# A change to a kernel

A Trainium2 kernel in Tile. Each change is traced through the code before it is run; then its result is given, and at the end why.

## The inputs

From the reference program:

~~~python
D_MODEL = 1024
BATCH = 1
SEQ = 256
DEPTH = 1
ATT_HEADS = 8
ATT_KV_HEADS = 2
ATT_HEAD_DIM = 64
ATT_GROUP = ATT_HEADS // ATT_KV_HEADS
WINDOW = 128
BLOCK = 128
ML_HEADS = 4
ML_HEAD_DIM = 128
ML_CHUNK = 64
CONV_WIDTH = 4
MEM_LEN = 256
X_HEADS = 4
X_HEAD_DIM = 128
N_GROUPS = 4
EXPERTS_PER_GROUP = 8
N_EXPERTS = N_GROUPS * EXPERTS_PER_GROUP
TOP_K = 2
D_EXPERT = 512
MOE_BLOCK = 128
EPS = 1e-6
ATT_Q = ATT_HEADS * ATT_HEAD_DIM
ATT_KV = ATT_KV_HEADS * ATT_HEAD_DIM
ML_W = ML_HEADS * ML_HEAD_DIM
MIX_WIDTH = ATT_Q + ML_W
IN_SPLITS = [ATT_Q, ATT_KV, ATT_KV, 2 * ML_W, ML_W, ML_W, 2 * ML_HEADS]
IN_COLS = sum(IN_SPLITS)
IN_OFFSETS = [int(v) for v in np.cumsum(IN_SPLITS)[:-1]]
DEPTH_2 = 2
N_MIXERS = 4
D_FF = 2816
REL_BUCKETS = 32
REL_MAX_DIST = 2048
REL_HEADS = 8
A_HEADS = 8
A_HEAD_DIM = D_MODEL // A_HEADS
IDX_HEADS = 8
IDX_DIM = 64
TOPK_MAX = 256
Q_BLOCK = 128
A_IN = 3 * D_MODEL + IDX_HEADS * IDX_DIM + IDX_DIM + IDX_HEADS
B_CHUNK = 128
B_GROUPS = 8
def setup_inputs(seed=0):
    out = dict(first_inputs(seed))
    for name, value in second_inputs(seed + 1).items():
        if name != "x":
            out[name + "_2"] = value
    return out
def setup_inputs(seed=0):
    import zlib
    import numpy as np
    out = dict(_drawn_inputs(seed))
    spreads = {}
    factors = {'norm_cross': 8.0,
     'norm_mem': 4.162,
     'b_router_group': 16.131,
     'b_router_expert': 4.452,
     'b_b_in_2': 4.06,
     'b_ln_g_2': 3.416,
     'b_ln_b_2': 8.0,
     'norm_ffn': 3.106,
     'b_b_sp_2': 3.334}
    for name, (base, spread) in spreads.items():
        noise = np.random.default_rng([zlib.crc32(name.encode()), seed]).standard_normal(out[name].shape)
        drawn = base * np.exp(spread * noise) if base else spread * noise
        out[name] = __import__('jax').numpy.asarray(drawn.astype(out[name].dtype))
    for name, factor in factors.items():
        out[name] = (out[name] * factor).astype(out[name].dtype)
    return out
~~~

## The kernel

This version passes the check below. Parts that the changes do not touch are left out, as marked.

~~~python
import math
from contextlib import ExitStack
import numpy as np
import concourse.bass as bass
import concourse.tile as tile
from concourse import mybir
F32 = mybir.dt.float32
F32R = mybir.dt.float32r
I32 = mybir.dt.int32
AF = mybir.ActivationFunctionType
ALU = mybir.AluOpType
AX = mybir.AxisListType
PSUM = bass.MemoryType.PSUM
DRAM = bass.MemoryType.DRAM
P = 128
S = 256
NT = 2
D = 1024
KD = 8
DFF = 2816
EPS = 1e-6
NEG = -1.0e30
R_RAW = 4
R_MORE = 0
R_W = 3
WIDE = True
WIDE2 = True
FINE = 6
FINE_O = 2
NE = 32
DE = 512
CAP = 42
EPB = 3
NB = (NE + EPB - 1) // EPB
NSLOT = NB * P
REL_BUCKETS = 32
REL_MAX_DIST = 2048
VEC_ROWS = (("norm_mix", 8), ("norm_att_out", 4), ("norm_ml_out", 4), ("norm_cross", 8), ("norm_mem", 8),
            ("norm_ffn", 8), ("conv_b", 8), ("conv_w", 32), ("norm_g_2", 48), ("norm_final", 8))
VEC = {}
_r = 0
# ... lines 42 to 44 left out
NVEC = _r
# ... lines 46 to 49 left out
def layout(given):
    f = np.float32
    c = constants()
    vec = np.concatenate([given[n].reshape(-1, P) for n, _ in VEC_ROWS], 0)
    def rows(w):
        return w.reshape(KD, P, -1).transpose(1, 0, 2).reshape(P, -1)
    def wide(v):
        return np.broadcast_to(v.reshape(1, -1), (P, v.size))
    rw = np.concatenate([given["w_router_group"][0], given["w_router_expert"][0]], 1)
    one = {"ident": c["ident"], "vecT": vec.T, "bg": wide(given["b_gates"]),
           "sink": wide(given["att_sinks"]), "distm": c["distm"], "causal": c["causal"], "tri": c["tri"]}
    two = {"rw": rows(rw), "rb": wide(np.concatenate([given["b_router_group"][0], given["b_router_expert"][0]])),
           "base": c["base"], "m3": c["m3"], "g4": c["g4"], "g32": c["g32"]}
    out = {k: v for k, v in given.items() if k not in ("b_gates", "att_sinks", "b_router_group", "b_router_expert",
                                                       "w_router_group", "w_router_expert", "conv_w", "conv_b",
                                                       "norm_mix", "norm_att_out", "norm_ml_out", "norm_cross",
                                                       "norm_mem", "norm_ffn", "norm_g_2")}
    out["pack0"] = np.concatenate([one[n] for n, _ in PACK0], 1).astype(f)
    out["pack1"] = np.concatenate([one[n] for n, _ in PACK1], 1).astype(f)
# ... lines 69 to 98 left out
    large = np.minimum(large, REL_BUCKETS - 1)
    bucket = np.where(d < me, d, large)
    onehot = (np.arange(REL_BUCKETS)[:, None] == bucket[None, :]).astype(f)
    return {"ident": ident, "tri": np.concatenate([tri_inc, tri_str, tril], 1), "distm": distm, "causal": causal,
            "base": base, "m3": m3, "g4": g4, "g32": g32, "esel": esel.reshape(P, NB * NE), "rel": onehot}
def weight_plan(io, stages):
    plan, starts, experts = [], set(), set()
    def add(kk, n, *parts, pair=False):
        plan.append((kk, n, list(parts), pair))
    def a(w, *cols):
        for kp in range(2):
            rows = slice(kp * 512, kp * 512 + 512)
            o, parts = 0, []
            for c, n in cols:
                parts.append((w[rows, c:c + n], o, n))
                o += n
            add(4, o, *parts)
    def b(w, c, count):
        for i in range(count):
            add(KD, 256, (w[:, c + i * 256:c + i * 256 + 256], 0, 256))
    def o(w, K):
        starts.update(range(len(plan), len(plan) + FINE_O))
        for half in range(2):
            for k0 in range(0, K, 4):
                kk = min(4, K - k0)
                add(kk, 512, (w[k0 * P:(k0 + kk) * P, half * 512:half * 512 + 512], 0, 512))
    def ffn(i, j):
        w = io["ffn_w_in_2"][i, j]
        for c in range(0, DFF, 256):
            a(w, (c, 256), (DFF + c, 256))
        o(io["ffn_w_out_2"][i, j], DFF // P)
    for s in stages:
        starts.update(range(len(plan), len(plan) + FINE))
        if s == "mix":
            w = io["w_in"][0]
# ... lines 134 to 141 left out
            o(io["w_out"][0], KD)
        elif s == "cross":
            b(io["w_cq"][0], 0, 2)
            a(io["w_ckv"][0], (512, 512))
            o(io["w_co"][0], 4)
        elif s == "moe":
            first = len(plan)
            def down(e):
                for kp in range(2):
                    add(2, 1024, (io["w_e_down"][0, e][kp * 256:kp * 256 + 256], 0, 1024))
            for e in range(NE):
                a(io["w_e_gate"][0, e], (0, 512))
                a(io["w_e_up"][0, e], (0, 512))
                if e:
                    down(e - 1)
            down(NE - 1)
            experts.update(range(first, len(plan)))
        elif s == "ma":
            w = io["a_w_in_2"][0]
            add(KD, P, (w[:, 3584:3656], 0, 72), (w[:, 3528:3584], 72, 56))
            b(w, 3072, 2)
            b(w, 0, 8)
            a(w, (2048, 512))
# ... lines 165 to 173 left out
                if g:
                    wo = io["b_w_out_2"][0][(g - 1) * 384:g * 384]
                    for half in range(2):
                        add(3, 512, (wo[:, half * 512:half * 512 + 512], 0, 512))
        elif s in ("f00", "f01", "f10", "f11"):
            ffn(int(s[1]), int(s[2]))
    return plan, starts, experts
class Net:
    def __init__(self, ctx, tc, io, plan):
        self.tc, self.nc, self.io = tc, tc.nc, io
        nc = self.nc
        self.uid = 0
        self.rel = None
        self.nrm, self.nxt, self.after = None, None, None
        plan, self.starts, self.experts = plan
        self.plan, self.at, self.prepared, self.fetched, self.raws, self.done = plan, 0, 0, 0, {}, {}
        self.cp = ctx.enter_context(tc.tile_pool(name="cst", bufs=1))
        self.rawp, self.live = [ctx.enter_context(tc.tile_pool(name="raw", bufs=R_RAW))], [0, 0]
        self.whp = ctx.enter_context(tc.tile_pool(name="wh", bufs=R_W))
        self.wlp = ctx.enter_context(tc.tile_pool(name="wl", bufs=R_W))
        self.xtp = ctx.enter_context(tc.tile_pool(name="xt", bufs=1))
        self.sm = ctx.enter_context(tc.tile_pool(name="sm", bufs=2))
        self.ps = ctx.enter_context(tc.tile_pool(name="ps", bufs=2, space=PSUM))
        self.x = self.cp.tile([P, NT, D], F32, name="x")
        p0 = self.cp.tile([P, sum(w for _, w in PACK0)], F32, name="pack0")
        nc.scalar.dma_start(p0, io["pack0"])
        for t in range(NT):
            nc.sync.dma_start(self.x[:, t], io["x"][t * P:(t + 1) * P])
        while self.fetched < min(2, len(plan)):
            self.fetch(self.fetched)
            self.fetched += 1
        p1 = self.cp.tile([P, sum(w for _, w in PACK1)], F32, name="pack1")
        nc.sync.dma_start(p1, io["pack1"])
        p2 = self.cp.tile([P, sum(w for _, w in PACK2)], F32, name="pack2")
        nc.sync.dma_start(p2, io["pack2"])
        self.v = v = {}
        for pk, pt in ((PACK0, p0), (PACK1, p1), (PACK2, p2)):
            o = 0
            for name, w in pk:
                v[name] = pt[:, o:o + w]
                o += w
        self.ident, self.vecT, self.causal, self.distm = v["ident"], v["vecT"], v["causal"], v["distm"]
        self.sink, self.bg = v["sink"], v["bg"]
        self.tri = v["tri"].rearrange("p (a j) -> p a j", a=3)
        self.ones = self.cp.tile([P, P], F32, name="ones")
        nc.vector.memset(self.ones, 1.0)
    def g(self, name, off, k):
        c = VEC[name] + off + k
        return self.vecT[:, c:c + 1]
    def n(self, s):
        self.uid += 1
        return f"{s}{self.uid}"
    def acc(self):
        return self.ps.tile([P, 512], F32, name=self.n("acc"), tag="acc", bufs=4)
    def ptr(self):
        return self.ps.tile([P, 512], F32, name=self.n("ptr"), tag="tr", bufs=2)
    def pmi(self):
        return self.ps.tile([P, 512], F32, name=self.n("pmi"), tag="mi", bufs=2)
    def t(self, pool, shape, tag, bufs=1, dt=F32):
        return pool.tile(list(shape), dt, name=self.n(tag), tag=tag, bufs=bufs)
    def bcast(self, dst, row):
        self.nc.gpsimd.dma_start(dst, bass.AP(tensor=row.tensor, offset=row.offset,
                                              ap=[[0, P]] + [list(a) for a in row.ap]))
    def fetch(self, i):
        kk, n, parts, _ = self.plan[i]
        q = 0 if self.live[0] < R_RAW else 1
        self.live[q] += 1
        raw = self.rawp[q].tile([P, 2048], F32, name=self.n("raw"), tag="raw")
        r = raw[:, :kk * n].rearrange("p (k n) -> p k n", k=kk)
        for src, off, cols in parts:
            self.nc.sync.dma_start(r[:, :, off:off + cols], src.rearrange("(k p) n -> p k n", p=P))
        self.raws[i] = q, r
    def prepare(self, i):
        kk, n, _, pair = self.plan[i]
        q, raw = self.raws.pop(i)
        self.live[q] -= 1
        hi = self.whp.tile([P, 2048], F32R, name=self.n("wh"), tag="wh")
        lo = self.wlp.tile([P, 2048], F32R, name=self.n("wl"), tag="wl")
        h = hi[:, :kk * n].rearrange("p (k n) -> p k n", k=kk)
        l = lo[:, :kk * n].rearrange("p (k n) -> p k n", k=kk)
        if pair:
            for g in range(2):
                rv = raw[:, :, g * P:(g + 1) * P].rearrange("p k (j c) -> p k j c", j=2)
                hv = h.rearrange("p k (j g c) -> p k j g c", j=2, g=2)[:, :, :, g]
                lv = l.rearrange("p k (j g c) -> p k j g c", j=2, g=2)[:, :, :, g]
                self.nc.scalar.copy(hv, rv)
                self.nc.vector.tensor_tensor(lv, rv, hv.bitcast(F32), ALU.subtract)
        else:
            d = -(-kk // 4) if i in self.starts else kk
            for k in range(0, kk, d):
                ks = slice(k, min(k + d, kk))
                self.nc.scalar.copy(h[:, ks], raw[:, ks])
                self.nc.vector.tensor_tensor(l[:, ks], raw[:, ks], h[:, ks].bitcast(F32), ALU.subtract)
        self.done[i] = (h, l)
    def piece(self, kk, n, look=True):
        i = self.at
        self.at += 1
        assert self.plan[i][:2] == (kk, n), (i, self.plan[i][:2], kk, n)
        if look or i >= self.prepared:
            self.ahead(i)
        return self.done.pop(i)
    def ahead(self, i):
        while self.prepared <= min(i + R_W - 1, len(self.plan) - 1):
            self.fetch_more()
            self.prepare(self.prepared)
            self.prepared += 1
    def fetch_more(self):
        while self.fetched < len(self.plan):
            if self.live[0] == R_RAW and (len(self.rawp) == 1 or self.live[1] == R_MORE or
                                          self.fetched not in self.experts):
                break
            self.fetch(self.fetched)
            self.fetched += 1
    def mm3(self, ps, ah, al, bh, bl, start, stop):
        mm = self.nc.tensor.matmul
        mm(ps, ah, bh, start=start, stop=False)
        mm(ps, ah, bl, start=False, stop=False)
        mm(ps, al, bh, start=False, stop=stop)
    def split(self, hi, lo, src):
        self.nc.scalar.copy(hi, src)
        self.nc.vector.tensor_tensor(lo, src, hi.bitcast(F32), ALU.subtract)
    def rsqrt(self, v):
        nc = self.nc
        sh = list(v.shape)
        def tl(tag, dt=F32):
            return self.sm.tile(sh, dt, name=self.n(tag), tag=tag, bufs=2)
# ... lines 300 to 313 left out
        o = self.sm.tile(sh, F32, name=self.n("rs_o"), tag="rs_o", bufs=3)
        nc.vector.scalar_tensor_tensor(o, q, 1.5 * 0.375, y, op0=ALU.add, op1=ALU.mult)
        return o
    def stats(self, x, ss, col, w=512):
        for t in range(NT):
            junk = self.sm.tile([P, 512], F32, name=self.n("junk"), tag="junk", bufs=1)
            self.nc.scalar.activation(junk[:, :w], x[:, t], AF.Square, accum_out=ss[:, t, col:col + 1])
    def rstd(self, ss, n, ncol=2):
        nc = self.nc
        v = self.sm.tile([P, NT], F32, name=self.n("rv"), tag="rv", bufs=2)
        if ncol == 2:
            nc.vector.tensor_tensor(v, ss[:, :, 0], ss[:, :, 1], ALU.add)
            src = v
        else:
            src = ss[:, :, 0]
        nc.vector.tensor_scalar(v, src, 1.0 / n, EPS, op0=ALU.mult, op1=ALU.add)
        return self.rsqrt(v)
    def transp(self, src, k0, hi, lo, d0, nk, g=None, wide=False):
        nc = self.nc
        for k in range(nk):
            pt = (self.pmi if wide and k % 2 else self.ptr)()[:, :S]
            for t in range(NT):
                nc.tensor.transpose(pt[:, t * P:(t + 1) * P], src[:, t, (k0 + k) * P:(k0 + k + 1) * P], self.ident)
            if g is None:
                self.split(hi[:, d0 + k], lo[:, d0 + k], pt)
            else:
                gc = self.g(g[0], g[1], k) if isinstance(g, tuple) else g[:, k:k + 1]
                nc.scalar.activation(hi[:, d0 + k], pt, AF.Copy, scale=gc)
                nc.vector.scalar_tensor_tensor(lo[:, d0 + k], pt, gc, hi[:, d0 + k].bitcast(F32),
                                               op0=ALU.mult, op1=ALU.subtract)
    def xt(self, pool=None, bufs=1):
        pool = pool or self.xtp
        return (pool.tile([P, KD, S], F32R, name=self.n("xh"), tag="xh", bufs=bufs),
                pool.tile([P, KD, S], F32R, name=self.n("xl"), tag="xl", bufs=bufs))
    def b8(self, pool):
        return pool.tile([P, 2048], F32, name=self.n("b8"), tag="b8", bufs=4)
    def b4(self, pool, n=1024):
        return pool.tile([P, 1024], F32, name=self.n("b4"), tag="b4", bufs=8)[:, :n]
    def norm_half(self, half):
# ... lines 353 to 355 left out
        hi, lo, ss = self.nrm
        k0 = half * 4
        if name == "norm_ffn":
            xT = hi.bitcast(F32)
            for k in range(k0, k0 + 4):
                pt = self.ptr()[:, :S]
                for t in range(NT):
                    self.nc.tensor.transpose(pt[:, t * P:(t + 1) * P], self.x[:, t, k * P:(k + 1) * P], self.ident)
                if k % 2 == 0:
                    self.nc.scalar.activation(xT[:, k], pt, AF.Copy, scale=self.g(name, 0, k))
                else:
                    self.nc.vector.tensor_scalar(xT[:, k], pt, self.g(name, 0, k), None, op0=ALU.mult)
                if k == 0:
                    self.lp = self.pmi()[:36, :S]
                rw = self.v["rw"].rearrange("p (k n) -> p k n", k=KD)
                self.nc.tensor.matmul(self.lp, rw[:, k], xT[:, k], start=k == 0, stop=k == KD - 1)
        else:
            self.transp(self.x, k0, hi, lo, k0, 4, (name, off + k0), WIDE)
        if half == 1 and self.at == 0:
            self.ahead(0)
        for h in (0, 1) if half and self.at == 0 else () if self.at == 0 else (half,):
            self.stats(self.x[:, :, h * 512:h * 512 + 512], ss, h)
        if half == 1:
            self.nrm = (hi, lo, self.rstd(ss, D))
    def norm_T(self, name, off):
        if self.nrm is None:
            self.nxt = (name, off)
            for half in range(2):
                self.norm_half(half)
        assert self.nxt == (name, off)
        out, self.nrm, self.nxt = self.nrm, None, self.after
        return out
    def rows_of(self, pool, rstd):
        nc = self.nc
        dg = self.t(pool, [P, NT, P], "rdg")
        for t in range(NT):
            nc.vector.tensor_scalar(dg[:, t], self.ident, rstd[:, t:t + 1], None, op0=ALU.mult)
        pr = self.pmi()[:, :S]
        nc.tensor.matmul(pr, self.ones, dg.rearrange("p t s -> p (t s)"), start=True, stop=True)
        rB = self.t(pool, [P, S], "rB")
        nc.scalar.copy(rB, pr)
        return rB
    def norm2_start(self, pool, off):
        nc = self.nc
        gg = self.t(self.sm, [P, KD], "gg", 1)
        a, b = VEC["norm_final"], VEC["norm_g_2"] + off
        nc.vector.tensor_tensor(gg, self.vecT[:, a:a + KD], self.vecT[:, b:b + KD], ALU.mult)
        gb = self.t(pool, [P, D], "gb")
        self.bcast(gb, self.io["norm_final"])
        self.n2 = gg, gb, self.t(self.sm, [P, NT, 2], "ss", 2), self.t(self.sm, [P, NT, 2], "ss2", 1)
    def norm2_half(self, half):
        nc = self.nc
        gg, gb, s1, s2 = self.n2
        if half == 0:
            self.nrm = self.xt()
        hi, lo = self.nrm[:2]
        cs = slice(half * 512, half * 512 + 512)
        self.transp(self.x, half * 4, hi, lo, half * 4, 4, gg[:, half * 4:half * 4 + 4], WIDE2)
        self.stats(self.x[:, :, cs], s1, half)
        for t in range(NT):
            nc.vector.tensor_tensor(self.x[:, t, cs], self.x[:, t, cs], gb[:, cs], ALU.mult)
        self.stats(self.x[:, :, cs], s2, half)
        if half == 0:
            return
# ... lines 420 to 430 left out
    def norm2_T(self):
        (hi, lo, r), self.nrm, self.nxt = self.nrm, None, self.after
        for t in range(NT):
            for half in range(2):
                cs = slice(half * 512, half * 512 + 512)
                self.nc.vector.tensor_scalar(self.x[:, t, cs], self.x[:, t, cs], self.r1[:, t:t + 1], None,
                                             op0=ALU.mult)
        return hi, lo, r
    def projA(self, xt, n, evac, mid=None):
        acc = [self.acc() for _ in range(NT)]
        for kp in range(2):
# ... lines 442 to 452 left out
    def projB(self, xt, evac, n=256):
        wh, wl = self.piece(KD, n)
        for j in range(n // P):
            cs = slice(j * P, j * P + P)
            ps = self.acc()[:, :S]
            for k in range(KD):
                self.mm3(ps, wh[:, k, cs], wl[:, k, cs], xt[0][:, k], xt[1][:, k], k == 0, k == KD - 1)
            evac(j, ps)
    def outproj(self, hi, lo, K, scale, mid=None, end=None):
        nc = self.nc
        for half in range(2):
            cs = slice(half * 512, half * 512 + 512)
            acc = [self.acc() for _ in range(NT)]
            def step(k, t, wh, wl):
                tt = slice(t * P, t * P + P)
                self.mm3(acc[t], hi[:, k, tt], lo[:, k, tt], wh, wl, k == 0, k == K - 1)
            def add(t):
                nc.vector.scalar_tensor_tensor(self.x[:, t, cs], acc[t], scale, self.x[:, t, cs],
                                               op0=ALU.mult, op1=ALU.add)
# ... lines 472 to 499 left out
    def final_norm(self, pool, row, out):
# ... lines 501 to 505 left out
        def end(half, t):
            cs = slice(half * 512, half * 512 + 512)
            junk = self.sm.tile([P, 512], F32, name=self.n("junk"), tag="junk", bufs=1)
# ... lines 509 to 521 left out
    def ffn(self, off, i, j, first=False, dp=None, last=None):
        nc, io = self.nc, self.io
        hi, lo, rstd = self.norm2_T() if first else self.norm_T("norm_g_2", off)
        KF = DFF // P
        with self.tc.tile_pool(name=self.n("ffn"), bufs=1) as pool:
            hhi = self.t(pool, [P, KF, S], "hhi", 1, F32R)
            hlo = self.t(pool, [P, KF, S], "hlo", 1, F32R)
            rel = self.rel_rows(pool, dp) if dp else None
            turn = None
            for jt in range(DFF // 256):
                if jt == 3 and rel:
                    rel()
                hn = self.t(pool, [P, NT, 256], "hn", 2)
                def evac(t, ps):
                    sg = self.t(pool, [P, 256], "sg", 2)
                    nc.scalar.activation(sg, ps[:, :256], AF.Silu, scale=rstd[:, t:t + 1])
                    nc.vector.scalar_tensor_tensor(hn[:, t], ps[:, 256:], rstd[:, t:t + 1], sg,
                                                   op0=ALU.mult, op1=ALU.mult)
                self.projA((hi, lo), 512, evac, turn)
                def turn(hn=hn, jt=jt):
                    pt = self.ptr()
                    for q in range(2):
                        for t in range(NT):
                            nc.tensor.transpose(pt[:, q * S + t * P:q * S + (t + 1) * P], hn[:, t, q * P:(q + 1) * P],
                                                self.ident)
                    self.split(hhi[:, 2 * jt:2 * jt + 2], hlo[:, 2 * jt:2 * jt + 2],
                               pt.rearrange("p (q s) -> p q s", q=2))
            self.outproj(hhi, hlo, KF, 0.5, turn, self.final_norm(pool, *last) if last else None)
    def mix(self):
        nc, io = self.nc, self.io
        with self.tc.tile_pool(name="mix", bufs=1) as pool:
# ... lines 553 to 565 left out
            def evkv(j, ps):
                if j == 0:
                    nc.vector.tensor_tensor(kT, ps, rB, ALU.mult)
                else:
                    nc.scalar.copy(vT, ps)
# ... lines 571 to 627 left out
            ch, cl = (pool.tile([P, KD, S], F32R, name=self.n("b8"), tag="b8", bufs=4) for _ in range(2))
# ... lines 629 to 688 left out
        def tl(tag):
            return self.t(pool, sh, "ml_" + tag)
# ... lines 691 to 790 left out
    def cross(self):
        nc, io = self.nc, self.io
        hi, lo, rstd = self.norm_T("norm_cross", 0)
        with self.tc.tile_pool(name="cross", bufs=1) as pool:
# ... lines 795 to 805 left out
            for t in range(NT):
# ... lines 807 to 825 left out
                for c in range(2):
# ... lines 827 to 829 left out
                    v = pt.rearrange("p (h s) -> p h s", h=4)
                    (nc.scalar.copy if c == 0 else nc.vector.tensor_copy)(pT[:, c, :, t * P:(t + 1) * P], v)
            self.projA(self.memT, 512, lambda t, ps: nc.scalar.copy(mv[:, t], ps))
            for h in range(4):
                po = self.pmi()[:, :S]
                for c in range(2):
                    nc.tensor.matmul(po, mv[:, c, h * P:(h + 1) * P], pT[:, c, h], start=c == 0, stop=c == 1)
                self.split(oh[:, h], ol[:, h], po)
            self.outproj(oh, ol, 4, 1.0)
    def moe(self, norm2=None):
        nc, io = self.nc, self.io
        with self.tc.tile_pool(name="moe", bufs=1) as pool:
            self.fetch_more()
            mv = self.v
            base, m3, rb = mv["base"], mv["m3"], mv["rb"]
            g4, g32 = mv["g4"], mv["g32"]
            esel = self.t(pool, [P, NB, NE], "esel")
            nc.gpsimd.dma_start(esel, io["c_esel"].rearrange("p (b e) -> p b e", b=NB))
            iota = self.t(pool, [P, S], "iota")
            nc.gpsimd.iota(iota, pattern=[[1, S]], base=0, channel_multiplier=0,
                           allow_small_or_imprecise_dtypes=True)
            xT, _, rstd = self.norm_T("norm_ffn", 0)
            xT = xT.bitcast(F32)
            lT = self.t(pool, [36, S], "lT")
            nc.vector.tensor_copy(lT, self.lp)
# ... lines 855 to 864 left out
            def rt(tag, n):
                return self.t(pool, [P, NT, n], tag) if n > 1 else self.t(pool, [P, NT], tag)
            def wide(v, n):
                return v[:, :, None].to_broadcast([P, NT, n])
# ... lines 869 to 871 left out
            gl, el = lg[:, :, 0:4], lg[:, :, 4:36]
            def first(v, mx, idx, n, tag):
                eq = rt(tag + "eq", n)
                for t in range(NT):
                    nc.vector.scalar_tensor_tensor(eq[:, t], v[:, t], mx[t], idx, op0=ALU.is_equal, op1=ALU.mult)
                return eq
            def least(v, tag):
                mi = rt(tag, 1)
                nc.vector.tensor_reduce(mi, v, axis=AX.X, op=ALU.min)
                return mi
            gm = rt("rgm", 1)
            nc.vector.tensor_reduce(gm, gl, axis=AX.X, op=ALU.max)
            gi = least(first(gl, [gm[:, t:t + 1] for t in range(NT)], g4, 4, "rg"), "rgi")
            off = rt("roff", 4)
            for t in range(NT):
# ... lines 887 to 900 left out
            A = self.t(pool, [P, NT, NE], "rA", 1, F32R)
# ... lines 902 to 940 left out
            def count_over():
                nc.vector.scalar_tensor_tensor(Go, ov, 2.0 ** -20, G, op0=ALU.mult, op1=ALU.mult)
                cnt = self.t(pool, [P, 1], "rcnt")
                nc.vector.scalar_tensor_tensor(tm, A.bitcast(F32), 2.0 ** -20, ov, op0=ALU.mult, op1=ALU.mult, accum_out=cnt)
                fp = self.pmi()[:, :1]
                nc.tensor.matmul(fp, self.ones, cnt, start=True, stop=True)
                nc.vector.tensor_copy(flag, fp)
            st = {}
            def prep(grp):
# ... lines 950 to 975 left out
                for b in range(grp * 2, grp * 2 + nblk):
# ... lines 977 to 980 left out
                    ST = self.t(pool, [P, S], "ST", 4, F32R)
# ... lines 982 to 992 left out
            def gathered(b, hf, yb):
                yh, yl = back[-1][1:]
                gcol = st["b", b][1]
                nc.scalar.activation(yh[:, hf], yb[hf], AF.Copy, scale=gcol)
                nc.vector.scalar_tensor_tensor(yl[:, hf], yb[hf], gcol, yh[:, hf].bitcast(F32),
                                               op0=ALU.mult, op1=ALU.subtract)
            def spread(hf):
                cs = slice(hf * 512, hf * 512 + 512)
                for t in range(NT):
                    pu = self.ptr()
                    tt = slice(t * P, t * P + P)
                    for n, (ST, yh, yl) in enumerate(back):
                        nc.tensor.matmul(pu, ST[:, tt], yh[:, hf], start=n == 0, stop=False)
                        nc.tensor.matmul(pu, ST[:, tt], yl[:, hf], start=False, stop=n == len(back) - 1)
                    nc.vector.tensor_tensor(self.x[:, t, cs], pu, self.x[:, t, cs], ALU.add)
            def down(e, hh, hl):
                b = e // EPB
                exps = [q for q in range(b * EPB, b * EPB + EPB) if q < NE]
                if e == exps[0]:
                    st["y"] = [self.pmi() for _ in range(2)]
                    back.append((st["b", b][0],) + tuple(self.t(pool, [P, 2, 512], q, 2, F32R) for q in ("yh", "yl")))
                yb = st["y"]
                w = [self.piece(2, 1024, False) for _ in range(2)] if e == NE - 1 else None
                def part(kk, hf, wh, wl):
                    cs = slice(hf * 512, hf * 512 + 512)
                    self.mm3(yb[hf], hh[:, kk], hl[:, kk], wh[:, kk % 2, cs], wl[:, kk % 2, cs],
                             e == exps[0] and kk == 0, e == exps[-1] and kk == 3)
                if e < NE - 1:
                    for kp in range(2):
                        wh, wl = self.piece(2, 1024)
                        for k in range(2):
                            for hf in range(2):
                                part(kp * 2 + k, hf, wh, wl)
                    if e == exps[-1]:
                        for hf in range(2):
                            gathered(b, hf, yb)
                        if b % 2:
                            for hf in range(2):
                                spread(hf)
                            back.clear()
                    return
                for hf in range(2):
                    for kk in range(4):
                        part(kk, hf, *w[kk // 2])
                    gathered(b, hf, yb)
                    spread(hf)
                    if norm2 is not None:
                        self.norm2_half(hf)
                    self.ahead(self.at - 2 + hf)
            for i, _ in enumerate(prep(0)):
                if i == 0:
# ... lines 1044 to 1048 left out
            for e in range(NE):
# ... lines 1050 to 1052 left out
                grp = b // 2
                if e == grp * 2 * EPB + 2 and grp + 1 < (NB + 1) // 2:
                    gen = prep(grp + 1)
                sl = slice((b % 2) * P, (b % 2) * P + P)
                xb = st[grp][1]
                h = self.expert_up(pool, e, (xb[0][:, :, sl], xb[1][:, :, sl]), m3[:, e % EPB:e % EPB + 1])
                if pend is not None:
                    down(*pend)
                pend = (e,) + h
                last = e == min(NE, (grp + 1) * 2 * EPB) - 1
                for i, _ in enumerate(gen):
                    if i >= 2 and not last:
                        break
            if norm2 is not None:
                self.norm2_start(pool, norm2)
            down(*pend)
    def overflow(self, pool, flag, xsh, xsl, Go):
        nc, io, tc = self.nc, self.io, self.tc
        rv = nc.values_load(flag[0:1, 0:1], min_val=0, max_val=2 * S)
        with tc.If(rv > 0):
            xs = self.t(pool, [P, D], "xs", 1)
            xT = pool.tile([P, KD, S], F32R, name=self.n("xh"), tag="xh", bufs=1).bitcast(F32)
            def over_w():
                w = pool.tile([P, KD, S], F32R, name=self.n("xl"), tag="xl", bufs=1).bitcast(F32)
                return w.rearrange("p a b -> p (a b)").rearrange("p (k n) -> p k n", k=4)
            for t in range(NT):
                nc.vector.tensor_tensor(xs, xsh[:, t].bitcast(F32), xsl[:, t].bitcast(F32), ALU.add)
                for k in range(KD):
                    pt = self.ptr()[:, :P]
                    nc.tensor.transpose(pt, xs[:, k * P:(k + 1) * P], self.ident)
                    nc.vector.tensor_scalar(xT[:, k, t * P:(t + 1) * P], pt, self.g("norm_ffn", 0, k), None,
                                            op0=ALU.mult)
            with tc.For_i(0, NE, 1) as e:
                gc = self.t(pool, [P, NT], "ogc", 1)
                nc.vector.tensor_copy(gc[:, :, None], Go[:, :, bass.ds(e, 1)])
                hs = []
                gu = [[self.acc() for _ in range(NT)] for _ in range(2)]
                for wi, name in enumerate(("w_e_gate", "w_e_up")):
                    for kp in range(2):
                        r = over_w()
                        nc.sync.dma_start(r, io[name][0, bass.ds(e, 1), kp * 512:kp * 512 + 512].rearrange(
                            "o (k p) n -> p (o k) n", p=P))
                        for k in range(4):
                            kk = kp * 4 + k
                            for t in range(NT):
                                nc.tensor.matmul(gu[wi][t], xT[:, kk, t * P:(t + 1) * P], r[:, k], start=kk == 0,
                                                 stop=kk == KD - 1)
                for t in range(NT):
                    sg = self.t(pool, [P, 512], "esg", 2)
                    nc.scalar.activation(sg, gu[0][t], AF.Silu)
                    h = self.t(pool, [P, 512], "eh", 2)
                    nc.vector.tensor_tensor(h, gu[1][t], sg, ALU.mult)
                    pt = self.ptr()
                    for k in range(4):
                        nc.tensor.transpose(pt[:, k * P:(k + 1) * P], h[:, k * P:(k + 1) * P], self.ident)
                    hT = self.t(pool, [P, 2, 512], "yh", 2, F32R).bitcast(F32)[:, 0].rearrange("p (k s) -> p k s", k=4)
                    nc.vector.tensor_copy(hT, pt.rearrange("p (k s) -> p k s", k=4))
                    hs.append(hT)
                for hf in range(2):
                    cs = slice(hf * 512, hf * 512 + 512)
                    r = over_w()
                    nc.sync.dma_start(r, io["w_e_down"][0, bass.ds(e, 1), :, cs].rearrange(
                        "o (k p) n -> p (o k) n", p=P))
                    for t in range(NT):
                        py = self.pmi()
                        for k in range(4):
                            nc.tensor.matmul(py, hs[t][:, k], r[:, k], start=k == 0, stop=k == 3)
                        nc.vector.scalar_tensor_tensor(self.x[:, t, cs], py, gc[:, t:t + 1], self.x[:, t, cs],
                                                       op0=ALU.mult, op1=ALU.add)
    def expert_up(self, pool, e, xb, mcol):
        nc, io = self.nc, self.io
        gu = []
        for name in ("w_e_gate", "w_e_up"):
            ps = self.acc()
            for kp in range(2):
                wh, wl = self.piece(4, 512)
                for k in range(4):
                    kk = kp * 4 + k
                    self.mm3(ps, xb[0][:, kk], xb[1][:, kk], wh[:, k], wl[:, k], kk == 0, kk == KD - 1)
            gu.append(ps)
        sg = self.t(pool, [P, 512], "esg", 2)
        nc.scalar.activation(sg, gu[0], AF.Silu)
        h = self.t(pool, [P, 512], "eh", 2)
        nc.vector.scalar_tensor_tensor(h, gu[1], mcol, sg, op0=ALU.mult, op1=ALU.mult)
        pt = self.ptr()
        for k in range(4):
            nc.tensor.transpose(pt[:, k * P:(k + 1) * P], h[:, k * P:(k + 1) * P], self.ident)
        hh = self.t(pool, [P, 4, P], "ehh", 2, F32R)
        hl = self.t(pool, [P, 4, P], "ehl", 2, F32R)
        self.split(hh, hl, pt.rearrange("p (k s) -> p k s", k=4))
        return hh, hl
    def rel_rows(self, pool, dp):
        nc, io = self.nc, self.io
# ... lines 1146 to 1149 left out
        scr = dp.tile([8, 384], F32, name="ascr")
        self.rel = dp.tile([P, 8 * 384], F32, name="ascr2")
        def run():
            ps = self.pmi()[:8, :384]
            nc.tensor.matmul(ps, tab, oneh, start=True, stop=True)
            rev = self.t(pool, [8, 384], "arev")
            nc.vector.tensor_copy(rev, ps)
            nc.gpsimd.dma_start(scr, rev)
            self.bcast(self.rel, scr.rearrange("h i -> (h i)"))
        return run
    def mixer_a(self):
        nc, io = self.nc, self.io
        with self.tc.tile_pool(name="ma", bufs=1) as pool, self.tc.tile_pool(name="mad", bufs=1, space=DRAM) as dp:
# ... lines 1163 to 1175 left out
            def evki(j, ps):
                nc.vector.tensor_tensor(ki[0:64], ps[0:64], rB[0:64], ALU.mult)
                nc.scalar.copy(wT[64:P], ps[64:P])
                nc.gpsimd.dma_start(ki[64:P], ki[0:64])
# ... lines 1180 to 1259 left out
            def weigh(h0):
                for h in range(h0, h0 + 4):
                    po = self.pmi()[:, :S]
                    hs = slice(h * P, h * P + P)
                    nc.tensor.matmul(po[:, 0:P], v[:, 0, hs], pT[:, 0, h, 0:P], start=True, stop=True)
                    nc.tensor.matmul(po[:, P:S], v[:, 0, hs], pT[:, 0, h, P:S], start=True, stop=False)
                    nc.tensor.matmul(po[:, P:S], v[:, 1, hs], pT[:, 1, h, P:S], start=False, stop=True)
                    self.split(oh[:, h], ol[:, h], po)
# ... lines 1268 to 1274 left out
    def mixer_b(self):
        nc, io = self.nc, self.io
        H = 3072
        with self.tc.tile_pool(name="mb", bufs=1) as pool:
# ... lines 1279 to 1290 left out
            def spatial_weights():
                nc.vector.tensor_tensor(ws, ws, self.tri[:, 2:3].to_broadcast([P, 8, P]), ALU.mult)
                for h0 in range(0, 8, 4):
                    pt = self.ptr()
                    for h in range(4):
                        nc.tensor.transpose(pt[:, h * P:(h + 1) * P], ws[:, h0 + h], self.ident)
                    nc.scalar.copy(wsT[:, h0:h0 + 4], pt.rearrange("p (h s) -> p h s", h=4))
                pt = self.ptr()[:, :8]
                nc.tensor.transpose(pt, bs, self.ident[:8, :8])
                nc.scalar.copy(bsT, pt)
            def zact(dst, ps, bb, t):
                z = self.t(pool, [P, 512], "zz", 2)[:, :ps.shape[-1]]
                nc.vector.scalar_tensor_tensor(z, ps, rstd[:, t:t + 1], bb, op0=ALU.mult, op1=ALU.add)
                nc.scalar.activation(dst, z, AF.Gelu_apprx_tanh)
# ... lines 1305 to 1307 left out
                def evv(t, ps, c=c, bb=bb):
                    dst = vn[:, t, c * 512:(c + 1) * 512]
                    zact(dst, ps, bb, t)
                    nc.vector.bn_stats(st[:, t, c], dst)
# ... lines 1312 to 1337 left out
            def norm_v(g):
                cs = slice(g * 384, (g + 1) * 384)
                for t in range(NT):
                    nc.vector.tensor_scalar(vn[:, t, cs], vn[:, t, cs], mv[:, t, 0:1], lr[:, t:t + 1],
                                            op0=ALU.subtract, op1=ALU.mult)
                nc.vector.tensor_tensor(vn[:, :, cs], vn[:, :, cs], lng[:, None, cs].to_broadcast([P, NT, 384]), ALU.mult)
                nc.vector.tensor_tensor(vn[:, :, cs], vn[:, :, cs], lnb[:, None, cs].to_broadcast([P, NT, 384]), ALU.add)
            def spatial(g, u):
                cs = slice(g * 384, (g + 1) * 384)
                for t in range(NT):
                    ps = self.ptr()[:, :384]
                    nc.tensor.matmul(ps, wsT[:, g], vn[:, t, cs], start=True, stop=True)
                    nc.vector.scalar_tensor_tensor(u[:, t], ps, bsT[:, g:g + 1], u[:, t], op0=ALU.add, op1=ALU.mult)
            def turned(u):
                yh = self.t(pool, [P, 3, S], "yTh", 2, F32R)
                yl = self.t(pool, [P, 3, S], "yTl", 2, F32R)
                self.transp(u, 0, yh, yl, 0, 3)
                return yh, yl
            def lower(g, y, half):
                wh, wl = self.piece(3, 512)
                for k in range(3):
                    for t in range(NT):
                        tt = slice(t * P, t * P + P)
                        self.mm3(out[half][t], y[0][:, k, tt], y[1][:, k, tt], wh[:, k], wl[:, k],
                                 g == 0 and k == 0, g == 7 and k == 2)
                    if half == 1 and g == 7 and k == 1 and self.nxt:
                        self.norm_half(0)
# ... lines 1365 to 1384 left out
STAGES = ("mix", "cross", "moe", "fin1", "f00", "ma", "f01", "f10", "mb", "f11", "fin2")
NORMS = {"mix": ("norm_mix", 0), "cross": ("norm_cross", 0), "moe": ("norm_ffn", 0), "ma": ("norm_g_2", 8),
         "f01": ("norm_g_2", 16), "f10": ("norm_g_2", 24), "mb": ("norm_g_2", 32), "f11": ("norm_g_2", 40)}
def body(tc, io, out, stages=STAGES):
    with ExitStack() as ctx:
        net = Net(ctx, tc, io, weight_plan(io, stages))
        with ExitStack() as first:
            for s, following in zip(stages, stages[1:] + (None,)):
                net.after = NORMS.get(following)
                if s == "mix":
                    net.keep = first.enter_context(tc.tile_pool(name="keep", bufs=1))
# ... lines 1396 to 1401 left out
                elif s == "f00":
                    net.ffn(0, 0, 0, "fin1" in stages,
                            ctx.enter_context(tc.tile_pool(name="rel", bufs=1, space=DRAM)) if following == "ma" else None)
# ... lines 1405 to 1417 left out
_INS = ["x", "mem", "norm_mix", "w_in", "b_gates", "conv_w", "conv_b", "att_sinks", "norm_att_out", "norm_ml_out",
# ... lines 1419 to 1422 left out
def kernel(**inputs):
# ... lines 1424 to 1430 left out
    arrays, io = {}, {}
    for name, a in given.items():
        arrays[f"in_{name}_dram"] = a
        io[name] = nc.dram_tensor(f"in_{name}_dram", a.shape, mybir.dt.from_np(a.dtype), kind="ExternalInput").ap()
    out = nc.dram_tensor("out_0_dram", (S, D), F32, kind="ExternalOutput").ap()
# ... lines 1436 to 1440 left out
~~~

## The check

Each version is built for the chip and then run in the instruction-level simulator with its race detector on. The run must end, and the outputs must be finite and agree with the reference within bounds. A version can fail by a data race, a semaphore race, a deadlock, NaN or inf, wrong values, a read of memory that it has not written, or a refusal by the build. The simulator fills memory that was never written with NaN and refuses most reads of bytes that still belong to an earlier tile. Tile gives a tile its slot at its first write; tiles of one tag take their slots in the order in which the code first writes them, while other ready work may be reordered; a deadlock over slots is found when the kernel is built.

## Change 1, to the kernel above

~~~diff
--- before.py
+++ after.py
@@ -21,7 +21,6 @@
 EPS = 1e-6
 NEG = -1.0e30
 R_RAW = 4
-R_MORE = 0
 R_W = 3
 WIDE = True
 WIDE2 = True
@@ -102,7 +101,7 @@
     return {"ident": ident, "tri": np.concatenate([tri_inc, tri_str, tril], 1), "distm": distm, "causal": causal,
             "base": base, "m3": m3, "g4": g4, "g32": g32, "esel": esel.reshape(P, NB * NE), "rel": onehot}
 def weight_plan(io, stages):
-    plan, starts, experts = [], set(), set()
+    plan, starts = [], set()
     def add(kk, n, *parts, pair=False):
         plan.append((kk, n, list(parts), pair))
     def a(w, *cols):
@@ -145,7 +144,6 @@
             a(io["w_ckv"][0], (512, 512))
             o(io["w_co"][0], 4)
         elif s == "moe":
-            first = len(plan)
             def down(e):
                 for kp in range(2):
                     add(2, 1024, (io["w_e_down"][0, e][kp * 256:kp * 256 + 256], 0, 1024))
@@ -155,7 +153,6 @@
                 if e:
                     down(e - 1)
             down(NE - 1)
-            experts.update(range(first, len(plan)))
         elif s == "ma":
             w = io["a_w_in_2"][0]
             add(KD, P, (w[:, 3584:3656], 0, 72), (w[:, 3528:3584], 72, 56))
@@ -177,7 +174,7 @@
                         add(3, 512, (wo[:, half * 512:half * 512 + 512], 0, 512))
         elif s in ("f00", "f01", "f10", "f11"):
             ffn(int(s[1]), int(s[2]))
-    return plan, starts, experts
+    return plan, starts
 class Net:
     def __init__(self, ctx, tc, io, plan):
         self.tc, self.nc, self.io = tc, tc.nc, io
@@ -185,10 +182,10 @@
         self.uid = 0
         self.rel = None
         self.nrm, self.nxt, self.after = None, None, None
-        plan, self.starts, self.experts = plan
+        plan, self.starts = plan
         self.plan, self.at, self.prepared, self.fetched, self.raws, self.done = plan, 0, 0, 0, {}, {}
         self.cp = ctx.enter_context(tc.tile_pool(name="cst", bufs=1))
-        self.rawp, self.live = [ctx.enter_context(tc.tile_pool(name="raw", bufs=R_RAW))], [0, 0]
+        self.rawp, self.live, self.spare = ctx.enter_context(tc.tile_pool(name="raw", bufs=R_RAW)), 0, []
         self.whp = ctx.enter_context(tc.tile_pool(name="wh", bufs=R_W))
         self.wlp = ctx.enter_context(tc.tile_pool(name="wl", bufs=R_W))
         self.xtp = ctx.enter_context(tc.tile_pool(name="xt", bufs=1))
@@ -236,17 +233,17 @@
                                               ap=[[0, P]] + [list(a) for a in row.ap]))
     def fetch(self, i):
         kk, n, parts, _ = self.plan[i]
-        q = 0 if self.live[0] < R_RAW else 1
-        self.live[q] += 1
-        raw = self.rawp[q].tile([P, 2048], F32, name=self.n("raw"), tag="raw")
+        own = self.live < R_RAW
+        self.live += own
+        raw = self.rawp.tile([P, 2048], F32, name=self.n("raw"), tag="raw") if own else self.spare.pop()
         r = raw[:, :kk * n].rearrange("p (k n) -> p k n", k=kk)
         for src, off, cols in parts:
             self.nc.sync.dma_start(r[:, :, off:off + cols], src.rearrange("(k p) n -> p k n", p=P))
-        self.raws[i] = q, r
+        self.raws[i] = own, r
     def prepare(self, i):
         kk, n, _, pair = self.plan[i]
-        q, raw = self.raws.pop(i)
-        self.live[q] -= 1
+        own, raw = self.raws.pop(i)
+        self.live -= own
         hi = self.whp.tile([P, 2048], F32R, name=self.n("wh"), tag="wh")
         lo = self.wlp.tile([P, 2048], F32R, name=self.n("wl"), tag="wl")
         h = hi[:, :kk * n].rearrange("p (k n) -> p k n", k=kk)
@@ -278,10 +275,7 @@
             self.prepare(self.prepared)
             self.prepared += 1
     def fetch_more(self):
-        while self.fetched < len(self.plan):
-            if self.live[0] == R_RAW and (len(self.rawp) == 1 or self.live[1] == R_MORE or
-                                          self.fetched not in self.experts):
-                break
+        while self.fetched < len(self.plan) and (self.live < R_RAW or self.spare):
             self.fetch(self.fetched)
             self.fetched += 1
     def mm3(self, ps, ah, al, bh, bl, start, stop):
@@ -371,9 +365,11 @@
                 self.nc.tensor.matmul(self.lp, rw[:, k], xT[:, k], start=k == 0, stop=k == KD - 1)
         else:
             self.transp(self.x, k0, hi, lo, k0, 4, (name, off + k0), WIDE)
-        if half == 1 and self.at == 0:
-            self.ahead(0)
-        for h in (0, 1) if half and self.at == 0 else () if self.at == 0 else (half,):
+        halves = (half,)
+        if self.at == 0:
+            halves = (0, 1) if half else ()
+            self.ahead(0 if half else -R_W)
+        for h in halves:
             self.stats(self.x[:, :, h * 512:h * 512 + 512], ss, h)
         if half == 1:
             self.nrm = (hi, lo, self.rstd(ss, D))
@@ -839,6 +835,8 @@
     def moe(self, norm2=None):
         nc, io = self.nc, self.io
         with self.tc.tile_pool(name="moe", bufs=1) as pool:
+            self.spare = [self.t(pool, [P, KD, S], q, 1, F32R).bitcast(F32).rearrange("p k s -> p (k s)")
+                          for q in ("xh", "xl")]
             self.fetch_more()
             mv = self.v
             base, m3, rb = mv["base"], mv["m3"], mv["rb"]
~~~

### Trace

1. The diff, hunk by hunk.
- `R_MORE` is removed.
- `weight_plan` loses the `experts` set (three hunks plus the return), and `Net` unpacks two values.
- `self.rawp` becomes one pool, `self.live` an integer and `self.spare` an empty list.
- `fetch` takes a tile of tag "raw" while `self.live < R_RAW`, otherwise `self.spare.pop()`.
- `prepare` takes `live` down by `own`.
- `fetch_more` loops while there is a raw slot or a spare.
- `norm_half` restates the order of `ahead` and `stats`.
- `moe` makes two spares from its pool, tags "xh" and "xl", `bufs` 1, 8 KiB per partition each, just before `self.fetch_more()`.

2. Are removed names still used? `R_MORE`, `experts` and `rawp[q]` have no remaining printed use. `weight_plan` returns a pair, and `plan, self.starts = plan` takes a pair. Parts of `body`, `kernel` and `weight_plan` are left out. The printed lines agree.

3. Does `norm_half` change behaviour? With `at == 0` and `half == 0`, `halves = ()` and `ahead(-3)` runs. Its test is `self.prepared <= min(-3 + 3 - 1, ...)`, so 0 <= -1, false, and nothing is emitted. With `half == 1`, `ahead(0)` runs and then stats for 0 and 1, as before. With `at` nonzero, `halves = (half,)`, as before. The hunk is neutral.

4. Does the integer count agree with the old one outside moe? The spare list is empty, so `fetch_more` stops at `live == 4`; the old loop stopped at `live[0] == R_RAW` because `len(self.rawp) == 1`. `fetch` in `__init__` runs twice with `live` 0 and 1. `own` is a bool, so `live += own` adds 1. The same trips result.

5. Are the spare views legal? A tile `[P, 8, 256]` F32R, bitcast to F32 and flattened, is `[P, 2048]`; `raw[:, :kk * n]` with `kk * n` = 4 × 512 or 2 × 1024 covers 2048 columns. The DMA writes from F32 DRAM to an F32 view, so there is no cast on the sync queue. Scalar and vector then read SBUF in `prepare`. `overflow` already uses these tags with this shape and `bufs=1`, so the pool gains no slot.

6. Which plan pieces go into the spares? Number the moe pieces from 0: expert 0 has gate 0, 1 and up 2, 3; expert 1 has gate 4, 5 and up 6, 7; then down(0) has 8, 9. The last piece of cross, index -1, normally calls `ahead(-1)`, which prepares through -1 + 2 = 1. Just before the last prepare `live` is 4, and after it 3. So raw holds 2, 3, 4. At the top of moe, `fetch_more` puts 5 in the fourth raw slot, 6 in the "xl" spare (`pop` takes the last) and 7 in the "xh" spare. Part of `outproj` is left out, so the offset could differ by a piece or two; the next step allows for that.

7. When are the spares read, and so released? The readers are `self.nc.scalar.copy(h[:, ks], raw[:, ks])` and the subtract in `prepare`. `prepare(6)` is emitted by `ahead(4)` and `prepare(7)` by `ahead(5)`, both from `piece` in `expert_up` for e = 1. Each needs a slot of tags "wh" and "wl", with `R_W = 3`. Piece 6 takes the slot of piece 3, and piece 7 that of piece 4; those go free only after the matmuls of expert 0's up and expert 1's gate. If nothing had been prepared at entry, the spares would be pieces 4 and 5, and piece 4 would need the slot of piece 1, still an expert 0 piece. On every count, releasing a spare needs expert matmuls.

8. Who else takes the "xh" and "xl" slots of the moe pool? `overflow` does: `xT = pool.tile([P, KD, S], F32R, ..., tag="xh", bufs=1)` and `over_w` with tag "xl". Each tag has one slot. The spare is written first, by the fetch DMA at the top of moe, so the tile of `overflow` gets the slot only after the spare's release. Where is `overflow` called? That call line is left out. `overflow` adds to `self.x`, and the last `down` runs `norm2_half` on `self.x`, so a correct call stands before that. `xsh` and `flag` come from the routing part. The gap 1044 to 1048, under `if i == 0:` in the `prep(0)` loop, stands before the expert loop; the gap 1050 to 1052 stands inside it.

9. What happens if the call is in the first gap? Inside the `If`, the first write of `xT`, `nc.vector.tensor_scalar(xT[:, k, ...])`, waits for the release of spare "xh", hence for `prepare(7)`, hence for expert matmuls. Can those go ahead of the `If`? The expert accumulators are `self.acc()`, tag "acc", and `overflow` writes four of that tag, `gu`, earlier in the code. First writes of one tag keep code order, so the expert accumulators must follow the `If` block, which is scheduled as one unit. The block waits on the experts and the experts wait on the block. This is a cycle, whatever the flag's run-time value, because slots are allocated at build.

10. Does `prep` add a second route to the same cycle? Its body is left out. `st[grp][1]` is a pair indexed `[:, :, sl]` with `sl` reaching 256 columns, the `[P, KD, S]` shape that `xt` produces under tags "xh" and "xl". If it comes from the moe pool, its first write waits for the spares, while expert 0's matmuls wait for it: the same cycle without `overflow`. If it comes from `xtp`, only step 9 counts. Which pool it is cannot be told from the printed lines.

11. Remaining places. `self.spare` never regains a tile, because `prepare` does not append; each spare is used once, and after 6 and 7 the loop falls back to four raw slots. No stale spare survives the pool's end, since both are popped by the `fetch_more` at the top if enough pieces remain, and the moe plan has 32 × 6 = 192 pieces. The fetch DMA and the later copies are ordered by Tile through the tile's dependencies; no race appears there. Data in 6 and 7 is complete: one part each, columns 0 to 512.

12. Weighing. Counts, views and `norm_half` close. The open point is the single-slot tags "xh" and "xl", held by weight pieces whose release needs wh slots freed by expert matmuls, while `overflow`, and perhaps `prep(0)`, takes the same slots earlier in the code. If the call stands before the experts, or the gathered pair uses the moe pool, the slot wait closes on itself and the build should find it. Only a late call together with a pair from `xtp` would escape. The riskiest access is the first write of "xh" after the spare; no printed line closes it. The forecast is a slot deadlock at build.

Verdict before the run: it deadlocks (chance of passing: 12 in 100).

### Result

The version deadlocked.

~~~text
DeadlockException: Deadlock detected!
Tile wh477_2529 (needed by I-2531, InstTensorCopy from kernel.py::262) is waiting for a slot of tag 'wh' of pool 'wh' (bufs=3); all of that tag's slots are held by wh333_1979, wh338_2019, wh474_2505.
Tile raw480_2552 (needed by I-2553, InstDMACopy from kernel.py::241) is waiting for a slot of tag 'raw' of pool 'raw' (bufs=4); all of that tag's slots are held by raw332_1977, raw337_2017, raw365_2133, raw476_2527.
Tile xh433_2345 (needed by I-2343, BassTileConditionalBlock from kernel.py::1070) is waiting for a slot of tag 'xh' of pool 'moe' (bufs=1); all of that tag's slots are held by xh363_2131.
Tile rpp1105_5467 (needed by I-5468, InstTensorScalarPtr from kernel.py::955) is waiting for a slot of tag 'rpp' of pool 'moe' (bufs=2); all of that tag's slots are held by rpp918_4598, rpp920_4603.
Tile Sg917_4597 (needed by I-4602, InstTensorScalarPtr from kernel.py::958) is waiting for a slot of tag 'Sg' of pool 'moe' (bufs=2); all of that tag's slots are held by Sg543_2859, Sg730_3728.
Tile s1921_4605 (needed by I-4606, InstTensorScalarPtr from kernel.py::957) is waiting for a slot of tag 's1' of pool 'moe' (bufs=1); all of that tag's slots are held by s1919_4600.
If the tiles on a line above must be live at the same time, raise bufs= for their tag or give some of them another tag.
  line 1434, in kernel: with tile.TileContext(nc) as tc:
~~~

## Trying a fix

Step 9 found this: `xh433`, wanted by the conditional block, waits for spare `xh363`, whose piece 7 waits behind `wh477` for one of three `wh` slots. `overflow` must write "xh" and "xl" before the spares do, so the loan has to begin after its block.

~~~diff
--- before.py
+++ after.py
@@ -836,6 +836,4 @@
         nc, io = self.nc, self.io
         with self.tc.tile_pool(name="moe", bufs=1) as pool:
-            self.spare = [self.t(pool, [P, KD, S], q, 1, F32R).bitcast(F32).rearrange("p k s -> p (k s)")
-                          for q in ("xh", "xl")]
             self.fetch_more()
             mv = self.v
@@ -1118,4 +1116,7 @@
                         nc.vector.scalar_tensor_tensor(self.x[:, t, cs], py, gc[:, t:t + 1], self.x[:, t, cs],
                                                        op0=ALU.mult, op1=ALU.add)
+        self.spare = [self.t(pool, [P, KD, S], q, 1, F32R).bitcast(F32).rearrange("p k s -> p (k s)")
+                      for q in ("xh", "xl")]
+        self.fetch_more()
     def expert_up(self, pool, e, xb, mcol):
         nc, io = self.nc, self.io
~~~

The block now takes "xh" and "xl" with no older tile in them, and the two fetches wait only for the block, not for expert matmuls. Tags, shapes and `bufs` stay, so the space total does too. Pieces 6 and 7 still use the spares. The remaining risk is the left-out call: `overflow` should run before the experts, and any later tile of these tags in left-out lines would wait on the spares. That risk looks small. Chance of passing: 88 in 100.

The patched version passed the check.

The run confirms that lending the slots after the block removes the deadlock; the patched version was not run on a chip. It cures the fault and adds no order among the experts. It gives up the part of the change that fetched pieces 6 and 7 during the routing and across the `If` block; only the fetches after it remain. That `overflow` is called before the experts was read from tile names, its call line being left out.

## Why change 1 failed

The rule, from the message and the stated Tile behaviour: a one-slot tag passes on only when its holder is released, and tiles of one tag are first written in code order. The holder's release must therefore not need work that must itself wait for the next taker. Before the change, no piece of the weight plan occupied the "xh" and "xl" slots of the moe pool. That the expert matmuls wait behind the block through the "acc" tag is likely; the message does not name that pair.

On a chip. The build stops while the instructions are being ordered, so no program exists and nothing reaches a chip.

The trace in hindsight. Steps 6 to 9 decided it. Step 6's count is borne out: pieces 0 and 1 were prepared, and piece 7 sat in "xh".

Steps 8 and 9 rested on the left-out call of `overflow`. The name `xh433` precedes `wh474`, which places the block before the expert pieces prepared in the loop. Step 10's second route, a guess about `prep`, is not the one reported. The patched version moves the spares behind the block. Its pass speaks against that route for a pair that `prep(0)` first writes after the block, since such a pair would again wait for the spares.

To carry over. When a prefetch borrows a single-slot pool tag, list every other tile of that tag, and check whether the borrower's release needs work that must wait for the next taker, through data or through the slot order of another tag. Count the tiles inside a conditional block too.
